# A change to a kernel

A Trainium2 kernel in raw Bass. Each change is traced through the code before it is run; then its result is given, and at the end why.

## The inputs

From the reference program:

~~~python
D_MODEL = 1024
BATCH = 1
SEQ = 2048
DEPTH = 1
D_INNER = 2 * D_MODEL
ATTN_HEADS = 16
ATTN_HEAD_DIM = 64
D_ATTN = ATTN_HEADS * ATTN_HEAD_DIM
DILATED_PATTERNS = ((128, 1), (512, 4), (2048, 16))
ATTN_BLOCK = 128
D_SSM = D_INNER - D_ATTN
SSM_HEAD_DIM = 64
SSM_HEADS = D_SSM // SSM_HEAD_DIM
SSM_GROUPS = 2
D_STATE = 128
CONV_K = 4
CHUNK = 128
D_CONV = D_SSM + 2 * SSM_GROUPS * D_STATE
D_IN_PROJ = 4 * D_ATTN + D_SSM + D_CONV + SSM_HEADS
NORM_EPS = 1e-6
DT_MIN = 1e-3
DT_MAX = 1e-1
kernel_name = 'hymba_dilated_attn_mamba2_hybrid'
_drawn_inputs = setup_inputs
def setup_inputs(seed: int = 0) -> dict:
    key = jax.random.key(seed)
    ks = jax.random.split(key, 12)
    f32 = jnp.float32
    x = jax.random.normal(ks[0], (BATCH, SEQ, D_MODEL), f32)
    norm_pre_w = 1.0 + 0.1 * jax.random.normal(ks[1], (DEPTH, D_MODEL), f32)
    w_in = jax.random.normal(ks[2], (DEPTH, D_MODEL, D_IN_PROJ), f32) * D_MODEL ** -0.5
    conv_w = jax.random.normal(ks[3], (DEPTH, CONV_K, D_CONV), f32) * CONV_K ** -0.5
    conv_b = 0.02 * jax.random.normal(ks[4], (DEPTH, D_CONV), f32)
    dt0 = jnp.exp(jax.random.uniform(ks[5], (DEPTH, SSM_HEADS), f32, math.log(DT_MIN), math.log(DT_MAX)))
    dt_bias = dt0 + jnp.log(-jnp.expm1(-dt0))
    a_log = jnp.log(jax.random.uniform(ks[6], (DEPTH, SSM_HEADS), f32, 1.0, 16.0))
    d_skip = 1.0 + 0.1 * jax.random.normal(ks[7], (DEPTH, SSM_HEADS), f32)
    ssm_norm_w = 1.0 + 0.1 * jax.random.normal(ks[8], (DEPTH, D_SSM), f32)
    w_out = jax.random.normal(ks[9], (DEPTH, D_INNER, D_MODEL), f32) * D_INNER ** -0.5
    norm_post_w = 1.0 + 0.1 * jax.random.normal(ks[10], (DEPTH, D_MODEL), f32)
    return {'x': x, 'norm_pre_w': norm_pre_w, 'w_in': w_in, 'conv_w': conv_w, 'conv_b': conv_b,
            'dt_bias': dt_bias, 'a_log': a_log, 'd_skip': d_skip, 'ssm_norm_w': ssm_norm_w,
            'w_out': w_out, 'norm_post_w': norm_post_w}
def setup_inputs(seed=0):
    import zlib
    import numpy as np
    out = dict(_drawn_inputs(seed))
    spreads = {}
    factors = {'conv_b': 2.979}
    for name, (base, spread) in spreads.items():
        noise = np.random.default_rng([zlib.crc32(name.encode()), seed]).standard_normal(out[name].shape)
        drawn = base * np.exp(spread * noise) if base else spread * noise
        out[name] = __import__('jax').numpy.asarray(drawn.astype(out[name].dtype))
    for name, factor in factors.items():
        out[name] = (out[name] * factor).astype(out[name].dtype)
    return out
~~~

## The kernel

This version passes the check below. Parts that the changes do not touch are left out, as marked.

~~~python
from contextlib import ExitStack
import numpy as np
import concourse.bass as bass
from concourse import mybir
ALU = mybir.AluOpType
ACT = mybir.ActivationFunctionType
F32 = mybir.dt.float32
F32R = mybir.dt.float32r
I32 = mybir.dt.int32
P = 128
SEQ = 2048
D_MODEL = 1024
HEADS = 16
HEAD_DIM = 64
D_ATTN = HEADS * HEAD_DIM
D_SSM = 1024
SSM_HEADS = 16
SSM_GROUPS = 2
HEADS_PER_GROUP = SSM_HEADS // SSM_GROUPS
D_STATE = 128
CONV_K = 4
CHUNK = 128
CHUNKS = SEQ // CHUNK
# ... lines 24 to 29 left out
TT = SEQ // P
# ... lines 31 to 33 left out
V_COL, G_COL, Z_COL = 2 * D_ATTN, 3 * D_ATTN, 4 * D_ATTN
# ... lines 35 to 57 left out
D_X0 = Z_COL + D_SSM
D_B0 = D_X0 + D_SSM
CLASSES = 4
def project(nc, dram, x, norm_pre_w, w_in, conv_w, conv_b):
    with ExitStack() as ctx:
        def sb(name, shape, dt=F32):
            return ctx.enter_context(nc.sbuf_tensor(name, shape, dt))
        def sem(name):
            return ctx.enter_context(nc.semaphore(name))
# ... lines 67 to 75 left out
        tok = sb("tok_tile", [P, TT, P])
        ident = sb("ident", [P, P])
# ... lines 78 to 86 left out
        mm = [ctx.enter_context(nc.psum_tensor(f"mm{i}", [P, BANK], F32)) for i in range(TB)]
        turn = [ctx.enter_context(nc.psum_tensor(f"turn{i}", [P, BANK], F32)) for i in range(4)]
        x_in = [sem(f"x_in{b}") for b in range(2)]
# ... lines 90 to 144 left out
        with nc.Block() as block:
# ... lines 146 to 192 left out
            def _(pool):
# ... lines 194 to 196 left out
                pool.affine_select(out=ident[:, :], in_=ident[:, :], compare_op=ALU.not_equal, fill=1.0,
                                   base=0, pattern=[[-1, P]], channel_multiplier=1).then_inc(consts_made, 1)
# ... lines 199 to 354 left out
            def _(pe):
                def multiply(pair, b, tb):
# ... lines 357 to 361 left out
                    for k in range(KT):
                        pe.matmul(mm[tb][:, :], w_hi[b][:, k, :], u_hi[:, k, block_cols(tb)], start=(k == 0), stop=False)
                        pe.matmul(mm[tb][:, :], w_hi[b][:, k, :], u_lo[:, k, block_cols(tb)], start=False, stop=False)
                        last = pe.matmul(mm[tb][:, :], w_lo[b][:, k, :], u_hi[:, k, block_cols(tb)],
                                         start=False, stop=(k == KT - 1))
                    last.then_inc(product[tb], 1)
                def turn_tile(kind, pair, b):
                    n = turn_index(kind, pair, b)
                    pe.wait_ge(fm_made[b], pair + 1)
                    for q in range(TB):
                        if not (isinstance(n, int) and n == 0):
                            pe.wait_ge(tok_made, (n - 1) * TB + q + 1)
                        for i in range(4):
                            tt = 4 * q + i
                            last = pe.transpose(turn[q][:, i * P:(i + 1) * P], fm[b][:, tt * P:(tt + 1) * P],
# ... lines 377 to 379 left out
                for i in range(TT):
                    pe.wait_ge(normed, i + 1)
                    for h in range(2):
                        if i >= 2:
                            pe.wait_ge(u_lo_made, 2 * (i - 2) + h + 1)
                        for k in range(4):
                            last = pe.transpose(turn[2 * (i % 2) + h][:, k * P:(k + 1) * P],
# ... lines 387 to 397 left out
                pe.transpose(turn[0][:, 0:rows], tap_rows[:, :], ident[0:rows, 0:rows]).then_inc(taps_turned, 1)
# ... lines 399 to 403 left out
                        for k, r, bb in turned_in(kind, pair, previous):
                            if bb == 1 - b:
                                if kind == "v" and isinstance(pair, int):
                                    pe.wait_ge(taps_halved, 1)
                                turn_tile(k, r, bb)
# ... lines 409 to 414 stand in the diff
SPAN = 128
UNITS = CLASSES * CLASS_BLOCKS + TT
# ... lines 417 to 440 stand in the diff
        dist, rem = masked[0][:, :].bitcast(I32), masked[1][:, :].bitcast(I32)
        count, near = masked[2], masked[3]
        cls_out = [sb(f"cls_out{b}", [P, CLASSES, CLASS_BLOCKS, WIDE]) for b in range(2)]
        cls_nat = [sb(f"cls_nat{b}", [P, CLASSES, CLASS_BLOCKS, WIDE]) for b in range(2)]
        nat_out = [sb(f"nat_out{b}", [P, TT, HEAD_DIM]) for b in range(2)]
        nat_min = [sb(f"nat_min{b}", [P, TT]) for b in range(2)]
        nat_sum = [sb(f"nat_sum{b}", [P, TT]) for b in range(2)]
        both_min = sb("both_min", [P, TT])
        drop = sb("drop", [P, 2, TT])
        weight = sb("weight", [P, 2, TT])
        part_sum = sb("part_sum", [P, 2, TT])
        denom = sb("denom", [P, TT])
        inv_denom = sb("inv_denom", [P, TT])
        scale = sb("scale", [P, 2, TT])
# ... lines 455 to 461 stand in the diff
                 for room in (part_a, part_b) for i in range(4)]
        dt_raw, size, expd, one_plus, log1, gap, is_tiny, keep = rooms
        dt, cum = (merged[:, 0:TT // 2, :, :].rearrange("p a b c -> p (a b c)")[:, i * SEG_LEN:(i + 1) * SEG_LEN]
                   for i in range(2))
        by_segment = "h (s j) -> s h j"
        dt_cols = sb("dt_cols", [P, 3])
        ps_s = [ctx.enter_context(nc.psum_tensor(f"ps_s{i}", [P, BANK], F32)) for i in range(S_BANKS)]
        ps_t = [ctx.enter_context(nc.psum_tensor(f"ps_t{i}", [P, BANK], F32)) for i in range(2)]
        ps_o = [ctx.enter_context(nc.psum_tensor(f"ps_o{i}", [P, BANK], F32)) for i in range(2)]
        ps_x = ctx.enter_context(nc.psum_tensor("ps_x", [P, BANK], F32))
        made = sem("made")
        masks_made = sem("masks_made")
        raw_in = {x: sem(f"{x}_in") for x in "qk"}
        high_made = {x: sem(f"{x}_high_made") for x in "qk"}
        split = {x: sem(f"{x}_split") for x in "qk"}
# ... lines 477 to 484 left out
        weighed = sem("weighed")
# ... lines 486 to 493 left out
        stored = sem("stored")
# ... lines 495 to 505 left out
        class Unit:
            def __init__(self, p):
                self.b, self.s = divmod(p, UNITS)
                self.group = self.s // GROUP
                if self.s < CLASS_UNITS:
                    n, c = divmod(self.s, CLASSES)
                    self.blocks = n + 1
                    self.q = q_class[self.b][:, c, n * P:(n + 1) * P]
                    self.k = [k[self.b][:, c * CLASS_LEN:c * CLASS_LEN + self.blocks * P] for k in (k_high, k_rest)]
                    self.mask = class_mask[:, CLASS_LEN - self.blocks * P:]
                    self.v = [v_cls[self.b][:, c * CLASS_BLOCKS + j, :] for j in range(self.blocks)]
                    self.min = cls_out[self.b][:, c, n, HEAD_DIM + 1:HEAD_DIM + 2]
                    self.sum = cls_out[self.b][:, c, n, HEAD_DIM:HEAD_DIM + 1]
                else:
                    n = self.s - CLASS_UNITS
                    first = max(n - 1, 0)
                    self.blocks = n + 1 - first
                    self.q = q_parts[self.b][:, n * P:(n + 1) * P]
                    self.k = [k[self.b][:, :].rearrange("p (c n i) -> p n c i", c=CLASSES, i=SHARE)[:, first:n + 1, :, :]
                              for k in (k_high, k_rest)]
                    self.mask = near_mask[:, :, :, :].rearrange("p n c i -> p (n c i)")[:, 2 * P - self.blocks * P:]
                    self.v = [v_nat[self.b][:, j, :] for j in range(first, n + 1)]
                    self.min = nat_min[self.b][:, n:n + 1]
                    self.sum = nat_sum[self.b][:, n:n + 1]
                self.width = self.blocks * P
        STEPS = 2 * UNITS
# ... lines 532 to 557 left out
        def copy_probs(eng, pair, p, copy):
            u, base = unit[p], pair * STEPS
# ... lines 560 to 593 left out
        with nc.Block() as block:
            @block.sync
            def _(sp):
                feat, tok = dram["feat"], dram["tok"]
# ... lines 598 to 614 left out
                def load_head(head, b, is_last=False):
# ... lines 616 to 629 left out
                    if b == 1:
                        wait(sp, x_read, (head - 1) * (TB // 2) + 1)
                        sp.dma_start(g[:, :], feat[bass.ds((head - 1) * HEAD_DIM + G_COL, P), :]).then_inc(g_in, 16)
                sp.dma_start(dt_raw, dram["dt"].rearrange(by_segment, s=SEGS)).then_inc(dt_in, 16)
                for j, src in enumerate((dt_bias, a_log)):
                    sp.dma_start(dt_cols[:, j:j + 1], src.rearrange("a h -> h a").unsqueeze(0)
                                 .broadcast_to([SEGS, SSM_HEADS, 1]), allow_slow_non_contiguous=True).then_inc(dt_in, 16)
                load_qk(0)
                load_head(0, 0)
                load_head(1, 1)
                for pair in range(1, HEADS // 2 - 1):
                    load_head(pair * 2, 0)
# ... lines 642 to 649 stand in the diff
                    sp.dma_start(dram["attn"][D_ATTN - P:D_ATTN, cols], gated[:, cols]).then_inc(last_out, 16)
# ... lines 651 to 656 stand in the diff
                pool.wait_ge(made, 3)
                pool.affine_select(out=ident[:, :], in_=ident[:, :], compare_op=ALU.not_equal, fill=1.0,
                                   base=0, pattern=[[-1, P]], channel_multiplier=1).then_inc(made, 1)
                pool.affine_select(out=near_mask[:, :, :, :], in_=near_mask[:, :, :, :], compare_op=ALU.is_ge, fill=BIG,
                                   base=SPAN - P, pattern=[[P, 2], [1, CLASSES], [CLASSES, SHARE]],
                                   channel_multiplier=-1).then_inc(made, 1)
                pool.wait_ge(made, 5)
                pool.affine_select(out=near_mask[:, :, :, :], in_=near_mask[:, :, :, :], compare_op=ALU.is_ge, fill=BIG,
                                   base=P, pattern=[[-P, 2], [-1, CLASSES], [-CLASSES, SHARE]],
                                   channel_multiplier=1).then_inc(made, 1)
# ... lines 667 to 672 stand in the diff
                def head_turn(head, b, has_before=True, has_next=True):
                    if has_before:
                        merge(pool, head - 1, 1 - b)
                    if has_next:
                        wait(pool, scored, head * UNITS)
                        if has_before:
                            pool.wait_ge(merge_part, head * 3)
                        for x in "qk":
                            pool.wait_ge(high_made[x], (head + 2) * TB)
                            take_rest(pool, x, 1 - b)
                            if x == "q":
                                pool.wait_ge(split[x], head + 2)
# ... lines 685 to 703 left out
            def _(dve):
# ... lines 705 to 758 left out
                def mask(pair, p):
                    u, base = unit[p], pair * STEPS
# ... lines 761 to 823 left out
                def body(pair):
                    if is_first(pair):
                        mask(pair, 0)
                        mask(pair, 1)
                        mask(pair, 2)
                    for p in range(STEPS):
                        ahead(mask, pair, p, 3)
                        if p % 4 != 2:
# ... lines 832 to 837 stand in the diff
                for n in range(4):
                    gate_read(n, HEADS // 2 - 1, last_banks[n])
            @block.scalar
            def _(act):
                def take_high(x, b, n, head):
                    if n == 0:
                        act.wait_ge(raw_in[x], (head + 1) * 32)
                        wait(act, scored, (head - 1) * UNITS)
# ... lines 846 to 848 left out
                act.activation(dt_cols[:, 2:3], dt_cols[:, 1:2], ACT.Exp).then_inc(dt_exped, 1)
# ... lines 850 to 856 left out
                def exponentiate(pair, p):
                    u, base = unit[p], pair * STEPS
# ... lines 859 to 890 left out
                def body(pair):
                    if is_first(pair):
                        exponentiate(pair, 0)
                    for p in range(STEPS):
                        ahead(exponentiate, pair, p, 1)
                        if p % 4 == 2:
                            copy_probs(act, pair, p, lambda o, i: act.activation(o, i, ACT.Copy))
# ... lines 898 to 904 stand in the diff
                    u, base = unit[p], pair * STEPS
                    if u.s == 0:
                        pe.wait_ge(split["q"], pair * 2 + u.b + 1)
                        pe.wait_ge(split["k"], pair * 2 + u.b + 1)
                        pe.wait_ge(q_sorted, pair * 2 + u.b + 1)
                    wait(pe, masked_made, base + bank_user(p) + 1)
# ... lines 911 to 913 left out
                def turn_probs(pair, p):
                    u, base = unit[p], pair * STEPS
                    pe.wait_ge(exped, base + p + 1)
                    wait(pe, probs_t_made[p % 2], pair * (STEPS // 2) + p // 2)
                    for j in range(u.blocks):
                        last = pe.transpose(ps_t[p % 2][:, j * P:(j + 1) * P], probs[p % RING][:, j * P:(j + 1) * P],
                                            ident[:, :])
                    last.then_inc(probs_turned, 1)
                def weigh(pair, p):
# ... lines 923 to 928 left out
                    for j in range(u.blocks):
                        last = pe.matmul(ps_o[u.group % 2][:, (u.s % GROUP) * HEAD_DIM:(u.s % GROUP + 1) * HEAD_DIM],
# ... lines 931 to 933 left out
                def turn_merged(n, pair, bank=ps_x):
# ... lines 935 to 937 left out
                    for j in range(TT // TB):
                        last = pe.transpose(bank[:, j * P:(j + 1) * P],
                                            merged[:, n * 4 + j, :, :].rearrange("p b f -> p (b f)"), ident[:, :])
                    last.then_inc(gate_turned, 1)
                def turn_dt():
                    pe.wait_ge(cum_made, 1)
                    for j, src in enumerate((cum, dt)):
                        for a in range(2):
                            last = pe.transpose(ps_x[:, (2 * j + a) * P:(2 * j + a + 1) * P],
# ... lines 947 to 962 left out
                        side(pair, p)
                pe.wait_ge(made, 7)
                loop_pairs(body)
                for p in range(STEPS - 2, STEPS):
                    weigh(HEADS // 2 - 1, p)
# ... lines 968 to 974 stand in the diff
        def sem(name):
# ... lines 976 to 1030 stand in the diff
        group = [slice(g * GW, (g + 1) * GW) for g in range(SSM_GROUPS)]
        heads_of = [slice(g * HEADS_PER_GROUP, (g + 1) * HEADS_PER_GROUP) for g in range(SSM_GROUPS)]
        y_flat = y[:, :, :].rearrange("p h d -> p (h d)")
        def spread(ap, n):
            return ap.unsqueeze(2).broadcast_to([P, ap.shape[1], n])
        def cum_of(c):
            return cum_tok[:, c, :]
        with nc.Block() as block:
            @block.sync
            def _(sp):
                def load_w_out(tiles):
                    for t in tiles:
                        sp.dma_start(wo_raw[:, t, :], w_out[t * P:(t + 1) * P, :]).then_inc(wo_in[t], 16)
                def tokens(c):
                    return slice(c * CHUNK, (c + 1) * CHUNK)
                def load_cum(c):
                    wait(sp, "seg_made", c)
                    wait(sp, "small_made", c)
                    sp.dma_start(cum_b[:, :, :].rearrange("p h l -> p (h l)"), dram["cum"][c:c + 1, :]
                                 .broadcast_to([P, SSM_HEADS * CHUNK])).then_inc(S["cum_in"], 16)
                def load_bc(c):
                    wait(sp, "cb_done", c)
                    wait(sp, "off_done", c)
                    sp.dma_start(bc_t[:, :, :], dram["feat"][D_B0:D_B0 + 4 * P, :]
                                 .rearrange("(q n) t -> n q t", n=P)[:, :, tokens(c)]).then_inc(S["bc_in"], 16)
                def load_b(c):
                    wait(sp, "states_done", c)
                    sp.dma_start(b_tok[:, :, :].rearrange("p g n -> p (g n)"), dram["tok"][tokens(c), D_B0:D_B0 + 2 * P])\
                      .then_inc(S["b_in"], 16)
                def load_xs(c):
                    wait(sp, "y_skip", c)
                    sp.dma_start(xs[:, :, :].rearrange("p h d -> p (h d)"), dram["tok"][tokens(c), D_X0:D_X0 + D_SSM])\
                      .then_inc(S["xs_in"], 16)
                def load_z(c):
                    wait(sp, "y_squared", 2 * c)
                    sp.dma_start(z2[:, :], dram["tok"][tokens(c), Z_COL:Z_COL + D_SSM]).then_inc(S["z_in"], 16)
                def load_attn(c):
                    wait(sp, "attn_lo_made", c)
                    sp.dma_start(attn_t[:, :, :], dram["attn"].rearrange("(k p) t -> p k t", p=P)[:, :, tokens(c)])\
                      .then_inc(S["attn_in"], 16)
                def load_residual(c):
                    wait(sp, "out_added", c)
                    sp.dma_start(x_res[:, :], x[tokens(c), :]).then_inc(S["x_in"], 16)
# ... lines 1074 to 1092 stand in the diff
                sp.dma_start(post_w[:, :], norm_post_w.broadcast_to([P, D_MODEL])).then_inc(S["post_in"], 16)
                load_residual(0)
                load_z(1)
                load_cum(2)
                load_bc(2)
                load_xs(2)
                load_b(2)
                load_attn(1)
                for c in range(1, CHUNKS):
                    if c + 1 < CHUNKS:
                        load_z(c + 1)
                    if c + 2 < CHUNKS:
                        load_cum(c + 2)
# ... lines 1106 to 1108 left out
                    if c + 2 < CHUNKS:
                        load_bc(c + 2)
                        load_xs(c + 2)
                        load_b(c + 2)
                    if c + 1 < CHUNKS:
                        load_attn(c + 1)
                store(LAST - 1)
                load_residual(LAST)
                store(LAST)
# ... lines 1118 to 1132 stand in the diff
                    pool.tensor_tensor(x_dt[:, :, :], xs[:, :, :], spread(dt_tok[:, c, :], HEAD_DIM), ALU.mult)\
                        .then_inc(S["x_dt_made"], 1)
                def x_to_end(c):
                    pool.wait_ge(S["grown_made"], c + 1)
                    pool.wait_ge(S["x_dt_made"], c + 1)
                    wait(pool, "states_done", c)
                    pool.tensor_tensor(x_end[:, :, :], x_dt[:, :, :], spread(grown[:, 1, :], HEAD_DIM), ALU.mult)\
                        .then_inc(S["x_end_made"], 1)
                def x_skip(c):
                    if c == 0:
                        pool.wait_ge(S["rows_in"], 32)
                    pool.tensor_tensor(xs[:, :, :], xs[:, :, :], spread(skip[:, :], HEAD_DIM), ALU.mult)\
                        .then_inc(S["skipped"], 1)
# ... lines 1146 to 1155 left out
                    pool.tensor_tensor(rstd[:, 0:2], mean[:, 0:2], minus_half[:, 0:2], ALU.pow).then_inc(S["y_rstd"], 1)
                def attn_low(c):
                    wait(pool, "out_done", 2 * c)
                    pool.wait_ge(S["attn_hi_made"], c + 1)
                    pool.tensor_tensor(mix_lo[:, 0:KA, :], attn_t[:, :, :], mix_hi[:, 0:KA, :].bitcast(F32),
                                       ALU.subtract).then_inc(S["attn_lo_made"], 1)
                def out_root(c):
                    pool.wait_ge(S["out_squared"], 2 * (c + 1))
                    pool.tensor_tensor(mean[:, 2:3], ssq[:, 2:3], ssq[:, 3:4], ALU.add).then_inc(S["out_mean"], 1)
                    pool.wait_ge(S["out_mean"], 2 * c + 1)
                    pool.tensor_scalar(mean[:, 3:4], mean[:, 2:3], 1.0 / D_MODEL, EPS, ALU.mult, ALU.add)\
                        .then_inc(S["out_mean"], 1)
                    pool.wait_ge(S["out_mean"], 2 * c + 2)
                    pool.tensor_tensor(rstd[:, 2:3], mean[:, 3:4], minus_half[:, 2:3], ALU.pow).then_inc(S["out_rstd"], 1)
                def add_residual(c):
# ... lines 1171 to 1176 stand in the diff
                fade(0)
                for c in range(CHUNKS):
                    if c < LAST:
                        x_times_dt(c + 1)
                    y_root(c)
                    if c < LAST:
# ... lines 1183 to 1195 left out
            def _(dve):
# ... lines 1197 to 1206 left out
                def small_exponents(c):
                    dve.wait_ge(S["cum_in"], (c + 1) * 16)
                    wait(dve, "grown_made", c)
                    last = cum_b[:, :, CHUNK - 1:CHUNK].rearrange("p h a -> p (h a)")
                    dve.tensor_copy(small[:, 0, :], last)
                    dve.tensor_tensor(small[:, 1, :], last, cum_of(c), ALU.subtract)
                    dve.tensor_copy(small[:, 2, :], cum_of(c)).then_inc(S["small_made"], 1)
                def segments(c):
                    wait(dve, "diag_done", c)
                    dve.tensor_tensor(decay[:, :, :], cum_b[:, :, :], spread(cum_of(c), CHUNK), ALU.subtract)\
                       .then_inc(S["seg_made"], 1)
                    dve.wait_ge(S["seg_made"], c + 1)
                    dve.tensor_scalar(decay[:, :, :], decay[:, :, :], 0.0, None, ALU.min).then_inc(S["seg_bounded"], 1)
                def weigh(c):
                    dve.wait_ge(S["cb_done"], c + 1)
                    dve.tensor_tensor(cb[:, :, :], ps_cb[:, 0:SSM_GROUPS * CHUNK].rearrange("p (g l) -> p g l", l=CHUNK),
                                      causal[:, :].unsqueeze(1).broadcast_to([P, SSM_GROUPS, CHUNK]), ALU.mult)\
                       .then_inc(S["cb_made"], 1)
                    dve.wait_ge(S["decayed"], c + 1)
                    dve.wait_ge(S["cb_made"], c + 1)
                    for g in range(SSM_GROUPS):
                        dve.tensor_tensor(decay[:, heads_of[g], :], decay[:, heads_of[g], :],
                                          cb[:, g, :].unsqueeze(1).broadcast_to([P, HEADS_PER_GROUP, CHUNK]),
                                          ALU.mult).then_inc(S["weighed_made"], 1)
                def off_and_skip(c):
                    dve.wait_ge(S["off_done"], c + 1)
                    dve.wait_ge(S["grown_made"], c + 1)
                    wait(dve, "y_turned", c)
                    for g in range(SSM_GROUPS):
                        dve.tensor_tensor(y[:, heads_of[g], :], ps_y[g][:, :].rearrange("p (h d) -> p h d", d=HEAD_DIM),
                                          spread(grown[:, 2, heads_of[g]], HEAD_DIM), ALU.mult).then_inc(S["y_off_made"], 1)
                    dve.wait_ge(S["skipped"], c + 1)
                    dve.wait_ge(S["y_off_made"], 2 * (c + 1))
                    dve.tensor_tensor(y[:, :, :], y[:, :, :], xs[:, :, :], ALU.add).then_inc(S["y_skip"], 1)
                def new_state(c):
                    dve.wait_ge(S["states_done"], c + 1)
                    dve.wait_ge(S["state_faded"], c + 1)
# ... lines 1244 to 1257 left out
                def out_scale(c):
                    if c == 0:
                        dve.wait_ge(S["post_in"], 16)
                    dve.wait_ge(S["out_rstd"], c + 1)
                    for h in range(2):
                        half = slice(h * BANK, (h + 1) * BANK)
                        dve.scalar_tensor_tensor(out=o_tok[:, half], in0=o_tok[:, half], scalar=rstd[:, 2:3],
                                                 in1=post_w[:, half], op0=ALU.mult, op1=ALU.mult)\
                           .then_inc(S["out_scaled"], 1)
                def mix_low(c):
                    for h in range(2):
                        dve.wait_ge(S["mix_hi_made"], 2 * c + h + 1)
# ... lines 1270 to 1278 stand in the diff
                take_low(PORTION[0])
                for c in range(CHUNKS):
                    diag_and_gate(c)
                    if c < LAST:
                        small_exponents(c + 1)
                        segments(c + 1)
# ... lines 1285 to 1300 left out
            def _(act):
# ... lines 1302 to 1308 left out
                def grow(c):
                    act.wait_ge(S["small_made"], c + 1)
                    wait(act, "state_faded", c)
                    act.activation(grown[:, :, :], small[:, :, :], ACT.Exp).then_inc(S["grown_made"], 1)
                def exp_decay(c):
                    act.wait_ge(S["seg_bounded"], c + 1)
                    act.activation(decay[:, :, :], decay[:, :, :], ACT.Exp).then_inc(S["decayed"], 1)
# ... lines 1316 to 1325 left out
                def mix_high(c):
                    act.wait_ge(S["attn_in"], (c + 1) * 16)
                    wait(act, "out_done", c * 2)
                    act.activation(mix_hi[:, 0:KA, :], attn_t[:, :, :], ACT.Copy).then_inc(S["attn_hi_made"], 1)
                    act.wait_ge(S["y_turned"], c + 1)
                    for h in range(2):
                        act.activation(mix_hi[:, KA + 4 * h:KA + 4 * h + 4, :],
                                       ps_turn[h][:, :].rearrange("p (k t) -> p k t", t=P), ACT.Copy)\
                           .then_inc(S["mix_hi_made"], 1)
                def out_read(c, h):
                    act.wait_ge(S["out_done"], 2 * c + h + 1)
                    if h == 0:
                        wait(act, "stored", c * 16)
# ... lines 1339 to 1346 stand in the diff
                    if c < LAST:
                        grow(c + 1)
                    scale_y(c)
                    if c < LAST:
                        exp_decay(c + 1)
# ... lines 1352 to 1364 left out
            def _(pe):
                def project(c, h):
# ... lines 1367 to 1378 left out
                    for kk in range(KO):
# ... lines 1380 to 1383 left out
                        last = pe.matmul(ps_out[h][:, :], mix_lo[:, kk, :], wo_hi[:, kk, cols_h],
                                         start=False, stop=(kk == KO - 1))
                    last.then_inc(S["out_done"], 1)
                def mix_b_and_c(c):
                    pe.wait_ge(S["bc_in"], (c + 1) * 16)
                    wait(pe, "state_made", c)
                    for g in range(SSM_GROUPS):
                        last = pe.matmul(ps_cb[:, g * CHUNK:(g + 1) * CHUNK], bc_t[:, g, :], bc_t[:, SSM_GROUPS + g, :],
                                         start=True, stop=True)
                    last.then_inc(S["cb_done"], 1)
                def read_state(c):
                    wait(pe, "state_made", c)
                    wait(pe, "y_diag_made", c)
                    for g in range(SSM_GROUPS):
                        last = pe.matmul(ps_y[g][:, :], bc_t[:, SSM_GROUPS + g, :],
                                         state[:, heads_of[g], :].rearrange("p h d -> p (h d)"), start=True, stop=True)
                    last.then_inc(S["off_done"], 1)
                def chunk_states(c):
# ... lines 1402 to 1404 left out
                    for g in range(SSM_GROUPS):
                        last = pe.matmul(ps_state[g][:, :], b_tok[:, g, :],
                                         x_end[:, heads_of[g], :].rearrange("p h d -> p (h d)"), start=True, stop=True)
                    last.then_inc(S["states_done"], 1)
                def diagonal(c):
# ... lines 1410 to 1412 left out
                    for h in range(SSM_HEADS):
                        at = (h % HEADS_PER_GROUP) * HEAD_DIM
                        last = pe.matmul(ps_y[h // HEADS_PER_GROUP][:, at:at + HEAD_DIM], decay[:, h, :], x_dt[:, h, :],
                                         start=True, stop=True)
                    last.then_inc(S["diag_done"], 1)
                def turn(c):
                    pe.wait_ge(S["y_scaled"], 2 * (c + 1))
                    wait(pe, "mix_lo_made", 2 * c)
                    for kk in range(KA):
                        last = pe.transpose(ps_turn[kk // 4][:, (kk % 4) * P:(kk % 4 + 1) * P],
# ... lines 1423 to 1442 left out
def hybrid_layer_kernel(nc, x, norm_pre_w, w_in, conv_w, conv_b, dt_bias, a_log, d_skip, ssm_norm_w, w_out,
                        norm_post_w, out):
    def scratch(name, shape):
        return nc.dram_tensor(name, shape, F32, kind="Internal").ap()
    dram = {
        "feat": scratch("feat", (FT * P, SEQ)),
        "tok": scratch("tok", (SEQ, FT * P)),
        "dt": scratch("dt_scratch", (SSM_HEADS, SEQ)),
        "cum": scratch("cum_scratch", (CHUNKS, SSM_HEADS * CHUNK)),
# ... lines 1452 to 1461 stand in the diff
    import numpy as _np
    import concourse.bacc as _bacc
    from concourse import mybir as _mybir
    from concourse.bass_utils import run_bass_kernel_spmd as _run
    nc = _bacc.Bacc("TRN2", target_bir_lowering=False, num_devices=1)
    arrays, args = {}, []
    for name in _INS:
        a = _np.ascontiguousarray(inputs[name])
        arrays[f"in_{name}_dram"] = a
        args.append(nc.dram_tensor(f"in_{name}_dram", a.shape, _mybir.dt.from_np(a.dtype), kind="ExternalInput").ap())
    args.append(nc.dram_tensor("out_dram", (1, SEQ, D_MODEL), F32, kind="ExternalOutput").ap())
# ... lines 1473 to 1475 left out
~~~

## The check

Each version is built for the chip and then run in the instruction-level simulator with its race detector on. The run must end, and the outputs must be finite and agree with the reference within bounds. A version can fail by a data race, a semaphore race, a deadlock, NaN or inf, wrong values, a read of memory that it has not written, or a refusal by the build. The simulator fills memory that was never written with NaN and refuses most reads of bytes that still belong to an earlier tile. The race detector takes semaphore waits and drains, with what follows from them, as order. Queue order serves between TensorE's matmuls and transposes, except in the row-tile case below; on another engine it does not order a compute instruction's write after an earlier compute instruction's read, whatever the distance. It also counts as data races, when nothing orders them, two engines on one PSUM bank and 32-partition quadrant, reads included; two matmuls from different row tiles of one tiling mode into one bank and quadrant; and two Pool instructions in which different Q7 cores both read or both write the same 16 partitions, the cores being counted from each operand's start partition. A wait on an engine's compute instruction covers its earlier compute instructions. Most reads of SBUF or PSUM bytes last written under another tensor's name are refused, padding included.

## Change 1, to the kernel above

~~~diff
--- before.py
+++ after.py
@@ -409,6 +409,9 @@
                 segment_steps(pe, step)
                 for tb in range(TB):
                     multiply(PAIRS, 0, tb)
+KO = 2 * D_MODEL // P
+KA = D_ATTN // P
+WO_AHEAD = 12
 CLASS_LEN = SEQ // CLASSES
 CLASS_BLOCKS = CLASS_LEN // P
 SHARE = P // CLASSES
@@ -417,24 +420,57 @@
 CLASS_UNITS = CLASSES * CLASS_BLOCKS
 GROUP = 8
 WIDE = HEAD_DIM + 2
-def attend(nc, dram, dt_bias, a_log, cum_tok, dt_tok):
+class EarlyScan:
+    def __init__(self, nc, ctx):
+        def sb(name, shape, dt=F32):
+            return ctx.enter_context(nc.sbuf_tensor(name, shape, dt))
+        self.cum_tok = sb("cum_tok", [P, CHUNKS, SSM_HEADS])
+        self.dt_tok = sb("dt_tok", [P, CHUNKS, SSM_HEADS])
+        self.ident = sb("ident_c", [P, P])
+        self.causal = sb("causal", [P, P])
+        self.minus_half = sb("minus_half", [P, 4])
+        self.skip = sb("skip", [P, SSM_HEADS])
+        self.norm_w = sb("norm_w", [P, KA])
+        self.cum_b = sb("cum_b", [P, SSM_HEADS, CHUNK])
+        self.xs = sb("xs", [P, SSM_HEADS, HEAD_DIM])
+        self.b_tok = sb("b_tok", [P, SSM_GROUPS, D_STATE])
+        self.bc_t = sb("bc_t", [P, 2 * SSM_GROUPS, CHUNK])
+        self.state = sb("state", [P, SSM_HEADS, HEAD_DIM])
+        self.small = sb("small", [P, 3, SSM_HEADS])
+        self.grown = sb("grown", [P, 3, SSM_HEADS])
+        names = ("made rows_in post_in wo_hi_made wo_lo_made xs_in z_in b_in bc_in cum_in attn_in x_in "
+                 "small_made grown_made seg_made seg_bounded decayed cb_done cb_made weighed_made x_dt_made "
+                 "x_end_made skipped states_done off_done y_off_made state_faded state_made y_skip diag_done "
+                 "y_diag_made y_gated y_squared mean_made y_rstd y_scaled y_turned mix_hi_made mix_lo_made "
+                 "attn_hi_made attn_lo_made out_done out_squared out_mean out_rstd out_scaled out_added stored").split()
+        self.sems = {n: ctx.enter_context(nc.semaphore("c_" + n)) for n in names}
+        self.wo_in = [ctx.enter_context(nc.semaphore(f"c_wo_in{t}")) for t in range(KO)]
+        with nc.sbuf_tensor("wo_raw", [P, KO, D_MODEL], F32) as self.wo_raw, \
+             nc.sbuf_tensor("seg", [P, SSM_HEADS, CHUNK], F32) as self.seg:
+            pass
+def attend(nc, dram, dt_bias, a_log, early, w_out, d_skip, ssm_norm_w):
     with ExitStack() as ctx:
         def sb(name, shape, dt=F32):
             return ctx.enter_context(nc.sbuf_tensor(name, shape, dt))
         def sem(name):
             return ctx.enter_context(nc.semaphore(name))
         S_BANKS, RING = 3, 4
+        cum_tok, dt_tok, S = early.cum_tok, early.dt_tok, early.sems
+        raw = {x: sb(f"raw_{x}", [P, SEQ]) for x in "qk"}
+        q_parts, q_class, k_high, k_rest, v_nat, v_cls = [], [], [], [], [], []
+        for b in range(2):
+            q_parts.append(sb(f"q_parts{b}", [P, SEQ], F32R))
+            q_class.append(sb(f"q_class{b}", [P, CLASSES, CLASS_LEN], F32R))
+            k_high.append(sb(f"k_high{b}", [P, SEQ], F32R))
+            k_rest.append(sb(f"k_rest{b}", [P, SEQ], F32R))
+            if b == 0:
+                g = sb("g", [P, SEQ])
+                gated = sb("gated", [P, SEQ])
+            v_nat.append(sb(f"v_nat{b}", [P, TT, HEAD_DIM]))
+            v_cls.append(sb(f"v_cls{b}", [P, CLASS_UNITS, HEAD_DIM]))
         ident = sb("ident_b", [P, P])
         near_mask = sb("near_mask", [P, 2, CLASSES, SHARE])
         class_mask = sb("class_mask", [P, CLASS_LEN])
-        raw = {x: sb(f"raw_{x}", [P, SEQ]) for x in "qk"}
-        q_parts = [sb(f"q_parts{b}", [P, SEQ], F32R) for b in range(2)]
-        q_class = [sb(f"q_class{b}", [P, CLASSES, CLASS_LEN], F32R) for b in range(2)]
-        k_high = [sb(f"k_high{b}", [P, SEQ], F32R) for b in range(2)]
-        k_rest = [sb(f"k_rest{b}", [P, SEQ], F32R) for b in range(2)]
-        g = sb("g", [P, SEQ])
-        v_nat = [sb(f"v_nat{b}", [P, TT, HEAD_DIM]) for b in range(2)]
-        v_cls = [sb(f"v_cls{b}", [P, CLASS_UNITS, HEAD_DIM]) for b in range(2)]
         masked = [sb(f"masked{r}", [P, BANK]) for r in range(RING)]
         probs = [sb(f"probs{r}", [P, BANK]) for r in range(RING)]
         probs_t = [sb(f"probs_t{r}", [P, BANK]) for r in range(RING)]
@@ -455,7 +491,6 @@
         part_a = sb("part_a", [P, TT, HEAD_DIM])
         part_b = sb("part_b", [P, TT, HEAD_DIM])
         merged = sb("merged", [P, TT, 2, HEAD_DIM])
-        gated = sb("gated", [P, SEQ])
         SEGS = P // SSM_HEADS
         SEG_LEN = SEQ // SEGS
         rooms = [room[:, :, :].rearrange("p a b -> p (a b)")[:, i * SEG_LEN:(i + 1) * SEG_LEN]
@@ -642,8 +677,26 @@
                     load_head(pair * 2 + 1, 1)
                 load_head(HEADS - 2, 0)
                 load_head(HEADS - 1, 1, is_last=True)
+                def load_w_out(tiles):
+                    for t in tiles:
+                        sp.dma_start(early.wo_raw[:, t, :], w_out[t * P:(t + 1) * P, :]).then_inc(early.wo_in[t], 16)
+                first = slice(0, CHUNK)
+                sp.dma_start(early.cum_b[:, :, :].rearrange("p h l -> p (h l)"), dram["cum"][0:1, :]
+                             .broadcast_to([P, SSM_HEADS * CHUNK])).then_inc(S["cum_in"], 16)
                 sp.wait_ge(split["k"], HEADS)
+                sp.wait_ge(weighed, (HEADS - 1) * UNITS)
+                load_w_out(range(0, WO_AHEAD // 2))
                 relayout(HEADS - 1, 1)
+                sp.dma_start(early.bc_t[:, :, :], dram["feat"][D_B0:D_B0 + 4 * P, :]
+                             .rearrange("(q n) t -> n q t", n=P)[:, :, first]).then_inc(S["bc_in"], 16)
+                sp.dma_start(early.b_tok[:, :, :].rearrange("p g n -> p (g n)"), tok[first, D_B0:D_B0 + 2 * P])\
+                  .then_inc(S["b_in"], 16)
+                sp.dma_start(early.xs[:, :, :].rearrange("p h d -> p (h d)"), tok[first, D_X0:D_X0 + D_SSM])\
+                  .then_inc(S["xs_in"], 16)
+                sp.dma_start(early.skip[:, :], d_skip.broadcast_to([P, SSM_HEADS])).then_inc(S["rows_in"], 16)
+                sp.dma_start(early.norm_w[:, :], ssm_norm_w.rearrange("a (n p) -> p (a n)", p=P),
+                             allow_slow_non_contiguous=True).then_inc(S["rows_in"], 16)
+                load_w_out(range(WO_AHEAD // 2, WO_AHEAD))
                 for n in range(TB):
                     sp.wait_ge(x_read, (HEADS // 2 - 1) * TB + n + 2)
                     cols = slice(n * BANK, (n + 1) * BANK)
@@ -651,6 +704,10 @@
                 sp.wait_ge(last_out, 16 * TB)
             @block.gpsimd
             def _(pool):
+                pool.memset(early.ident[:, :], 0.0).then_inc(S["made"], 1)
+                pool.memset(early.causal[:, :], 1.0).then_inc(S["made"], 1)
+                pool.memset(early.minus_half[:, :], -0.5).then_inc(S["made"], 1)
+                pool.memset(early.state[:, :, :], 0.0).then_inc(S["made"], 1)
                 pool.memset(ident[:, :], 0.0).then_inc(made, 1)
                 pool.memset(near_mask[:, :, :, :], 0.0).then_inc(made, 1)
                 pool.iota(dist, pattern=[[-1, CLASS_LEN]], base=CLASS_LEN - P, channel_multiplier=1).then_inc(made, 1)
@@ -667,6 +724,12 @@
                 pool.wait_ge(masks_made, 7)
                 pool.affine_select(out=class_mask[:, :], in_=class_mask[:, :], compare_op=ALU.is_ge, fill=BIG,
                                    base=CLASS_LEN - P, pattern=[[-1, CLASS_LEN]], channel_multiplier=1).then_inc(made, 1)
+                pool.wait_ge(S["made"], 4)
+                pool.affine_select(out=early.ident[:, :], in_=early.ident[:, :], compare_op=ALU.not_equal, fill=1.0,
+                                   base=0, pattern=[[-1, P]], channel_multiplier=1).then_inc(S["made"], 1)
+                pool.affine_select(out=early.causal[:, :], in_=early.causal[:, :], compare_op=ALU.is_ge, fill=0.0,
+                                   base=0, pattern=[[1, P]], channel_multiplier=-1).then_inc(S["made"], 1)
+                pool.wait_ge(S["made"], 6)
                 def store(pair):
                     pool.wait_ge(x_read, (pair + 1) * TB + 1)
                     pool.dma_start(dram["attn"][bass.ds(pair * P, P), :], gated[:, :]).then_inc(stored, 16)
@@ -832,6 +895,17 @@
                             copy_most(pair, p)
                         side(pair, p)
                 loop_pairs(body)
+                dve.wait_ge(S["cum_in"], 16)
+                last = early.cum_b[:, :, CHUNK - 1:CHUNK].rearrange("p h a -> p (h a)")
+                dve.tensor_copy(early.small[:, 0, :], last)
+                dve.tensor_tensor(early.small[:, 1, :], last, cum_tok[:, 0, :], ALU.subtract)
+                dve.tensor_copy(early.small[:, 2, :], cum_tok[:, 0, :]).then_inc(S["small_made"], 1)
+                dve.wait_ge(weighed, (HEADS - 1) * UNITS)
+                dve.tensor_tensor(early.seg[:, :, :], early.cum_b[:, :, :],
+                                  cum_tok[:, 0, :].unsqueeze(2).broadcast_to([P, SSM_HEADS, CHUNK]), ALU.subtract)\
+                   .then_inc(S["seg_made"], 1)
+                dve.wait_ge(S["seg_made"], 1)
+                dve.tensor_scalar(early.seg[:, :, :], early.seg[:, :, :], 0.0, None, ALU.min).then_inc(S["seg_bounded"], 1)
                 merge_drops(HEADS - 1, 1)
                 merge_scales(HEADS - 1, 1)
                 merge(dve, HEADS - 1, 1)
@@ -898,7 +972,11 @@
                         side(pair, p)
                 loop_pairs(body)
                 group_read(HEADS // 2 - 1, STEPS - 1)
+                act.wait_ge(S["small_made"], 1)
+                act.activation(early.grown[:, :, :], early.small[:, :, :], ACT.Exp).then_inc(S["grown_made"], 1)
                 weights(HEADS - 1)
+                act.wait_ge(S["seg_bounded"], 1)
+                act.activation(early.seg[:, :, :], early.seg[:, :, :], ACT.Exp).then_inc(S["decayed"], 1)
             @block.tensor
             def _(pe):
                 def score(pair, p):
@@ -968,7 +1046,7 @@
                 pe.wait_ge(masked_made, HEADS * UNITS)
                 for n in range(TB):
                     turn_merged(n, HEADS // 2 - 1, last_banks[n])
-def scan_and_project(nc, dram, cum_tok, dt_tok, x, w_out, d_skip, ssm_norm_w, norm_post_w, out):
+def scan_and_project(nc, dram, early, x, w_out, norm_post_w, out):
     with ExitStack() as ctx:
         def sb(name, shape, dt=F32):
             return ctx.enter_context(nc.sbuf_tensor(name, shape, dt))
@@ -976,55 +1054,36 @@
             return ctx.enter_context(nc.semaphore(name))
         def ps(name):
             return ctx.enter_context(nc.psum_tensor(name, [P, BANK], F32))
-        KO = 2 * D_MODEL // P
-        KA = D_ATTN // P
         HD = SSM_HEADS * HEAD_DIM
         GW = HEADS_PER_GROUP * HEAD_DIM
         LAST = CHUNKS - 1
-        ident = sb("ident_c", [P, P])
-        causal = sb("causal", [P, P])
+        cum_tok, dt_tok, S, wo_in, wo_raw = early.cum_tok, early.dt_tok, early.sems, early.wo_in, early.wo_raw
+        ident, causal, minus_half, skip, norm_w = early.ident, early.causal, early.minus_half, early.skip, early.norm_w
+        cum_b, xs, b_tok, bc_t, state = early.cum_b, early.xs, early.b_tok, early.bc_t, early.state
+        small, grown = early.small, early.grown
+        wo_lo = sb("wo_lo", [P, KO, D_MODEL], F32R)
+        decay = sb("decay", [P, SSM_HEADS, CHUNK])
         wo_hi = sb("wo_hi", [P, KO, D_MODEL], F32R)
-        with nc.sbuf_tensor("wo_raw", [P, KO, D_MODEL], F32) as wo_raw:
-            pass
-        wo_lo = sb("wo_lo", [P, KO, D_MODEL], F32R)
         mix_hi = sb("mix_hi", [P, KO, P], F32R)
         mix_lo = sb("mix_lo", [P, KO, P], F32R)
         post_w = sb("post_w", [P, D_MODEL])
-        norm_w = sb("norm_w", [P, KA])
-        skip = sb("skip", [P, SSM_HEADS])
-        cum_b = sb("cum_b", [P, SSM_HEADS, CHUNK])
-        decay = sb("decay", [P, SSM_HEADS, CHUNK])
-        xs = sb("xs", [P, SSM_HEADS, HEAD_DIM])
         x_dt = sb("x_dt", [P, SSM_HEADS, HEAD_DIM])
         x_end = sb("x_end", [P, SSM_HEADS, HEAD_DIM])
         y = sb("y", [P, SSM_HEADS, HEAD_DIM])
         z2 = sb("z2", [P, HD])
-        b_tok = sb("b_tok", [P, SSM_GROUPS, D_STATE])
-        bc_t = sb("bc_t", [P, 2 * SSM_GROUPS, CHUNK])
-        state = sb("state", [P, SSM_HEADS, HEAD_DIM])
         attn_t = sb("attn_t", [P, KA, P])
         x_res = sb("x_res", [P, D_MODEL])
         o_tok = sb("o_tok", [P, D_MODEL])
         cb = sb("cb", [P, SSM_GROUPS, CHUNK])
-        small = sb("small", [P, 3, SSM_HEADS])
-        grown = sb("grown", [P, 3, SSM_HEADS])
         ssq = sb("ssq", [P, 4])
         mean = sb("mean", [P, 4])
         rstd = sb("rstd", [P, 4])
-        minus_half = sb("minus_half", [P, 4])
         PORTION = [range(i * KO // 4, (i + 1) * KO // 4) for i in range(4)]
         ps_state = [ps("ps_state0"), ps("ps_state1")]
         ps_cb = ps_state[0]
         ps_turn = [ps("ps_turn0"), ps("ps_turn1")]
         ps_y = [ps("ps_y0"), ps("ps_y1")]
         ps_out = [ps("ps_out0"), ps("ps_out1")]
-        names = ("made rows_in post_in wo_hi_made wo_lo_made xs_in z_in b_in bc_in cum_in attn_in x_in "
-                 "small_made grown_made seg_made seg_bounded decayed cb_done cb_made weighed_made x_dt_made "
-                 "x_end_made skipped states_done off_done y_off_made state_faded state_made y_skip diag_done "
-                 "y_diag_made y_gated y_squared mean_made y_rstd y_scaled y_turned mix_hi_made mix_lo_made "
-                 "attn_hi_made attn_lo_made out_done out_squared out_mean out_rstd out_scaled out_added stored").split()
-        S = {n: sem("c_" + n) for n in names}
-        wo_in = [sem(f"c_wo_in{t}") for t in range(KO)]
         def wait(eng, name, value):
             if value > 0:
                 eng.wait_ge(S[name], value)
@@ -1074,19 +1133,10 @@
                 def store(c):
                     sp.wait_ge(S["out_added"], c + 1)
                     sp.dma_start(out[tokens(c), :], o_tok[:, :]).then_inc(S["stored"], 16)
-                load_cum(0)
-                load_bc(0)
-                load_b(0)
-                load_xs(0)
-                load_w_out(range(0, 2))
-                sp.dma_start(skip[:, :], d_skip.broadcast_to([P, SSM_HEADS])).then_inc(S["rows_in"], 16)
-                sp.dma_start(norm_w[:, :], ssm_norm_w.rearrange("a (n p) -> p (a n)", p=P),
-                             allow_slow_non_contiguous=True).then_inc(S["rows_in"], 16)
                 load_z(0)
+                load_cum(1)
                 load_attn(0)
-                load_w_out(range(2, 8))
-                load_cum(1)
-                load_w_out(range(8, KO))
+                load_w_out(range(WO_AHEAD, KO))
                 load_bc(1)
                 load_b(1)
                 load_xs(1)
@@ -1118,15 +1168,6 @@
                 sp.wait_ge(S["stored"], 16 * CHUNKS)
             @block.gpsimd
             def _(pool):
-                pool.memset(ident[:, :], 0.0).then_inc(S["made"], 1)
-                pool.memset(causal[:, :], 1.0).then_inc(S["made"], 1)
-                pool.memset(minus_half[:, :], -0.5).then_inc(S["made"], 1)
-                pool.memset(state[:, :, :], 0.0).then_inc(S["made"], 1)
-                pool.wait_ge(S["made"], 4)
-                pool.affine_select(out=ident[:, :], in_=ident[:, :], compare_op=ALU.not_equal, fill=1.0,
-                                   base=0, pattern=[[-1, P]], channel_multiplier=1).then_inc(S["made"], 1)
-                pool.affine_select(out=causal[:, :], in_=causal[:, :], compare_op=ALU.is_ge, fill=0.0,
-                                   base=0, pattern=[[1, P]], channel_multiplier=-1).then_inc(S["made"], 1)
                 def x_times_dt(c):
                     pool.wait_ge(S["xs_in"], (c + 1) * 16)
                     wait(pool, "diag_done", c)
@@ -1171,6 +1212,7 @@
                     pool.wait_ge(S["out_scaled"], 2 * (c + 1))
                     pool.wait_ge(S["x_in"], 16 * (c + 1))
                     pool.tensor_tensor(o_tok[:, :], o_tok[:, :], x_res[:, :], ALU.add).then_inc(S["out_added"], 1)
+                pool.wait_ge(S["made"], 6)
                 x_times_dt(0)
                 x_to_end(0)
                 x_skip(0)
@@ -1270,9 +1312,6 @@
                         at = slice(KA + 4 * h, KA + 4 * h + 4)
                         dve.tensor_tensor(mix_lo[:, at, :], ps_turn[h][:, :].rearrange("p (k t) -> p k t", t=P),
                                           mix_hi[:, at, :].bitcast(F32), ALU.subtract).then_inc(S["mix_lo_made"], 1)
-                dve.wait_ge(S["made"], 6)
-                small_exponents(0)
-                segments(0)
                 weigh(0)
                 off_and_skip(0)
                 new_state(0)
@@ -1339,8 +1378,6 @@
                     act.activation(o_tok[:, h * BANK:(h + 1) * BANK], ps_out[h][:, :], ACT.Copy)
                     act.activation(ps_out[h][:, :], ps_out[h][:, :], ACT.Square,
                                    accum_out=ssq[:, 2 + h:3 + h]).then_inc(S["out_squared"], 1)
-                grow(0)
-                exp_decay(0)
                 take_high(PORTION[0])
                 for c in range(CHUNKS):
                     square_y(c)
@@ -1452,10 +1489,10 @@
         "attn": scratch("attn", (D_ATTN, SEQ)),
     }
     project(nc, dram, x[0], norm_pre_w, w_in[0], conv_w[0], conv_b)
-    with nc.sbuf_tensor("cum_tok", [P, CHUNKS, SSM_HEADS], F32) as cum_tok, \
-         nc.sbuf_tensor("dt_tok", [P, CHUNKS, SSM_HEADS], F32) as dt_tok:
-        attend(nc, dram, dt_bias, a_log, cum_tok, dt_tok)
-        scan_and_project(nc, dram, cum_tok, dt_tok, x[0], w_out[0], d_skip, ssm_norm_w, norm_post_w, out[0])
+    with ExitStack() as ctx:
+        early = EarlyScan(nc, ctx)
+        attend(nc, dram, dt_bias, a_log, early, w_out[0], d_skip, ssm_norm_w)
+        scan_and_project(nc, dram, early, x[0], w_out[0], norm_post_w, out[0])
 _INS = ["x", "norm_pre_w", "w_in", "conv_w", "conv_b", "dt_bias", "a_log", "d_skip", "ssm_norm_w", "w_out",
         "norm_post_w"]
 def kernel(**inputs):
~~~

### Trace

1. Hunks in order.
- New constants `KO`=16, `KA`=8, `WO_AHEAD`=12.
- New `EarlyScan`: persistent buffers, the scan's semaphores, then `wo_raw` and `seg`, allocated and released at once.
- `attend`: the order of `raw`, `q_parts`, `q_class`, `k_high`, `k_rest`, `g`, `gated`, `v_nat`, `v_cls` changes.
- SP in `attend`: loads of `cum_b`, `wo_raw` tiles 0 to 11, `bc_t`, `b_tok`, `xs`, `skip`, `norm_w`.
- Pool in `attend`: the constants. DVE: `small` and `seg`. ACT: `grown`, and Exp on `seg`.
- `scan_and_project`: takes the early objects, allocates `wo_lo`, `decay`, `wo_hi` first, and drops the chunk-0 loads, constants, `small_exponents(0)`, `segments(0)`, `grow(0)`, `exp_decay(0)`.
- The driver holds one ExitStack over both phases.

2. Do the aliases fall where intended? Persistent bytes per partition: `cum_tok` 1024, `dt_tok` 1024, `ident` 512, `causal` 512, `minus_half` 16, `skip` 64, `norm_w` 32, `cum_b` 8192, `xs` 4096, `b_tok` 1024, `bc_t` 2048, `state` 4096, `small` 192, `grown` 192: 23024. From that base, `wo_raw` takes 0 to 64 KiB and `seg` 64 to 72 KiB. In `attend`: `raw_q` 0-8, `raw_k` 8-16, `q_parts0` 16-24, `q_class0` 24-32, `k_high0` 32-40, `k_rest0` 40-48, `g` 48-56, `gated` 56-64, `v_nat0` 64-68, `v_cls0` 68-72. A `wo_raw` tile is 4 KiB, so tiles 0 to 5 lie over `raw_q`, `raw_k`, `q_parts0`; tiles 6 to 11 over `q_class0`, `k_high0`, `k_rest0`. Tiles 12 to 15, over `g` and `gated`, stay for the next phase. The layout matches the intent.

3. Space in `attend`. The reordered group is 16384 + 65536 + 16384 + 16384 = 114688. Masks and identity 3584 give 118272; the three rings of four 24576 give 142848; `cls_out` and `cls_nat` 16896 give 159744; `nat_out` 8192, `nat_min`/`nat_sum` 256 and the small merge tensors 704 give 168896; `part_a`, `part_b`, `merged` 16384 and `dt_cols` 12 give 185292. With 23024 the sum is 208316, below about 208 KiB (what the Trainium skill's SBUF page gives as usable). It fits.

4. Space in the scan. `wo_lo` and `wo_hi` 131072, `decay` 8192, `mix_hi`/`mix_lo` 16384, eight 4096-byte tensors 32768, `cb` 1024, `ssq`/`mean`/`rstd` 48: 189488. With 23024 this is 212512, about 300 bytes below the limit. The tensors only moved between owners, so the total is what it was before.

5. May `load_w_out(range(0, 6))` overwrite live bytes? The waits are `sp.wait_ge(split["k"], HEADS)` and `sp.wait_ge(weighed, (HEADS - 1) * UNITS)`. With 32 units per head the second value is 480, the whole of heads 0 to 14, if `weighed` counts units; its increment is left out. Head 14 is the last user of the b=0 buffers. Its scores precede its weighs through `masked_made` and `exped`. For `raw_q`, the Pool code takes "q" before "k" and a wait on an engine's compute instruction covers its earlier compute instructions. The q and k buffers close on those two waits.

6. Can the new SP wait starve PE? `relayout(HEADS - 1, 1)` now follows the 480 wait. `score` for head 15 waits `q_sorted` at 16, one count per head, which is not a bare DMA increment of 16. The body of `relayout` is left out; the names `cls_out` and `cls_nat` suggest it moves head 15's class outputs, which come after weigh 480 anyway. No cycle is visible in printed lines, though the body cannot be checked.

7. `early.cum_b` is loaded from `dram["cum"][0:1, :]` inside the phase that writes `dram["cum"]`. By queue order alone, a DMA that reads what an earlier DMA wrote is not ordered after it, on the same queue or another. The storing DMA and its waits are left out, so this is open, resting on waits that may already stand in SP's stream.

8. DVE chain: `tensor_copy(small[:, 0])`, subtract, copy with `small_made`, on disjoint slots of `small`. Then `dve.wait_ge(weighed, (HEADS - 1) * UNITS)`, then `early.seg` is written over `v_nat0`/`v_cls0`. Their last readers are head 14's weighs, hence ordered. `seg_made` 1 precedes the in-place min; `seg_bounded` 1 precedes ACT's Exp; `decayed` becomes 1. ACT waits `small_made` 1 before writing `grown`. DVE reaches these instructions without anything from `weights(HEADS - 1)`, and PE's final weighs need only `copy_probs`, already issued by then. No cycle shows.

9. Semaphore values carried over. `segments(1)` raises `seg_made` to 2 and waits for 2; `load_cum(1)` waits `seg_made` 1 and `small_made` 1, both met. `load_cum(1)` brings `cum_in` to 32, what `small_exponents(1)` wants. `bc_in`, `b_in`, `xs_in` stand at 16 for chunk 0 and `rows_in` at 32. `made` is 6. `weigh(0)` wants `decayed` 1 and `cb_made` 1. All counts agree.

10. Now the name of the bytes that `weigh(0)` reads. Its operand is `decay[:, heads_of[g], :]`, both input and output. `decay` is `sb("decay", [P, SSM_HEADS, CHUNK])` in `scan_and_project`, placed after `wo_lo` (64 KiB), so at 64 to 72 KiB: exactly the bytes of `seg`. The values are the right ones. Who wrote them under the name `decay`? Formerly `segments(0)` by `dve.tensor_tensor(decay[:, :, :], ...)` and `exp_decay(0)`; both calls are deleted. The remaining first write is `segments(1)`, behind `wait(dve, "diag_done", 1)`, after chunk 0's `weigh` and `diagonal`. The writer in place is ACT's `activation(early.seg[:, :, :], ...)`, a tensor named "seg". The list taken from `early` includes `wo_raw`, `small`, `grown`, `cum_b`, but no `seg`.

11. So chunk 0's `weigh` reads bytes last written under another tensor's name, which the check refuses. `wo_raw` escapes because the scan reads it as `early.wo_raw`, the object that was loaded. `small`, `grown`, `cum_b`, `xs`, `b_tok`, `bc_t`, `state` likewise keep one object each.

12. Constants: Pool's `affine_select` on `early.ident` and `early.causal` follow `pool.wait_ge(S["made"], 4)`; `weigh(0)` and `turn(0)` read them only in the next Block, after Pool's `wait_ge(S["made"], 6)`. Operands of the added instructions lie in SBUF and are legal for DVE, ACT and Pool.

13. Weighing. The read of `decay` at chunk 0 happens on every schedule and has no writer under that name. The unseen order of the `dram["cum"]` store is only a possible race, and the unseen `relayout` only a possible stall; neither has printed evidence against it. The forecast is a refused read of memory still holding another tensor's data, at `weigh(0)`.

Verdict before the run: it reads memory that it has not written, or goes out of bounds (chance of passing: 6 in 100).

### Result

The version read memory that it had not written, or went out of bounds.

~~~text
RuntimeError: Attempt to read data for sbuf tensor decay (id: 92) accessed memory that's potentially conflicting with
  - seg (line 449, 
~~~

## Trying a fix

Steps 10 and 11 hold: `decay` (id 92) is refused over `seg`, whose allocation is line 449, where the message is cut. The repair must give the scan the `seg` object and still reserve its 8192 bytes. Every `decay` use follows from that one binding.

~~~diff
--- before.py
+++ after.py
@@ -1063,5 +1063,6 @@
         small, grown = early.small, early.grown
         wo_lo = sb("wo_lo", [P, KO, D_MODEL], F32R)
-        decay = sb("decay", [P, SSM_HEADS, CHUNK])
+        sb("decay_room", [P, SSM_HEADS, CHUNK])
+        decay = early.seg
         wo_hi = sb("wo_hi", [P, KO, D_MODEL], F32R)
         mix_hi = sb("mix_hi", [P, KO, P], F32R)
~~~

Every scan access to `decay` now names the tensor that attention wrote. `decay_room` is never accessed and keeps `wo_hi` off those bytes, so the total stays 212512. Using a released handle has a precedent in `wo_raw`. The counts do not change. A race in the left-out order of the `dram["cum"]` store, or in the reuse of attention's buffers, could still show, but the run had already got as far as reading `decay`. Chance of passing: 85 in 100.

The patched version passed the check.

The pass confirms that reading chunk 0's Exp result through the writer's object is accepted. By the count in step 4, `decay_room` keeps the total at 212512 bytes. Addresses, instructions and waits stay the same, so the patch only quiets the check on names; the patched version was not run on a chip. It adds no order and gives up no part of the change.

## Why change 1 failed

The deciding rule is the check's own: most reads of SBUF or PSUM bytes last written under another tensor's name are refused. The kernel before the change kept it because `segments(0)`, `exp_decay(0)` and `weigh(0)` all used the one object `decay`. Both names cover the same 8192 bytes, and `dve.wait_ge(S["decayed"], c + 1)` waits for the Exp. To a chip the name makes no difference (not run), so only the checker objects to it.

The trace in hindsight. Steps 10 and 11 decided it: the deleted writers, the shared 64 to 72 KiB, and no `seg` in the list taken from `early`. Step 10 calls `segments(1)` the remaining first write of `decay`, but `weigh(0)` itself writes its product there before that; it does so after the read, so the forecast stands. Step 1 says that the scan drops the chunk-0 loads, but `load_z(0)`, `load_attn(0)` and `load_residual(0)` stay there; this does not touch the forecast. The recounts hold: 23024 persistent bytes, 208316 in `attend`, 212512 in the scan with about 300 to spare, and 480 for 15 heads of 32 units.

Steps 5, 6 and 7 rested partly on left-out lines: the increment of `weighed`, the body of `relayout`, and the store to `dram["cum"]`. The patched version keeps all those lines and passed, so the simulator found neither the possible stall nor the possible race. The pass does not settle the race for a chip.

To carry over. When a phase's first computation moves into an earlier phase and hands over its result through overlapping SBUF bytes, check that the first reader uses the tensor object that was written; equal addresses and correct semaphore counts do not satisfy this check.
